# A change to a kernel

A Trainium2 kernel in Tile. Each change is traced through the code before it is run; then its result is given, and at the end why.

## The inputs

From the reference program:

~~~python
D_MODEL = 1024
BATCH = 1
SEQ = 512
DEPTH = 2
MEM_LEN = 256
GRID_W = 64
CHUNK = 128
Q_BLOCK = 128
EPS = 1e-6
GM_GROUPS = 4
GM_GROUP_DIM = 128
GM_WIDTH = GM_GROUPS * GM_GROUP_DIM
HEAD_DIM = 64
N_Q_HEADS = 8
N_KV_HEADS = 2
Q_PER_KV = N_Q_HEADS // N_KV_HEADS
ATT_WIDTH = N_Q_HEADS * HEAD_DIM
KV_WIDTH = N_KV_HEADS * HEAD_DIM
ROPE_THETA = 10000.0
MIX_WIDTH = GM_WIDTH + ATT_WIDTH
IN_WIDTH = 2 * GM_WIDTH + ATT_WIDTH + 2 * KV_WIDTH
SPLITS = (GM_WIDTH, 2 * GM_WIDTH, 2 * GM_WIDTH + ATT_WIDTH, 2 * GM_WIDTH + ATT_WIDTH + KV_WIDTH)
X_HEADS = 4
X_HEAD_DIM = D_MODEL // X_HEADS
N_EXPERTS = 16
EC_FACTOR = 2
EXPERT_FF = 1024
kernel_name = 'hybrid_gmlp_gqa_ec_encoder'
_drawn_inputs = setup_inputs
def setup_inputs(seed: int = 0) -> dict:
    key = jax.random.key(seed)
    ks = jax.random.split(key, 24)
    def nrm(k, shape, scale):
        return jax.random.normal(k, shape, jnp.float32) * scale
    def gain(k, shape):
        return 1.0 + 0.05 * jax.random.normal(k, shape, jnp.float32)
    L, D = DEPTH, D_MODEL
    return {
        'x': nrm(ks[0], (BATCH, SEQ, D), 1.0),
        'mem': nrm(ks[1], (BATCH, MEM_LEN, D), 1.0),
        'mix_norm_g': gain(ks[2], (L, D)),
        'w_in': nrm(ks[3], (L, D, IN_WIDTH), D ** -0.5),
        'gm_v_norm_g': gain(ks[4], (L, GM_WIDTH)),
        'gm_w_s': nrm(ks[5], (L, GM_GROUPS, CHUNK, CHUNK), CHUNK ** -0.5),
        'gm_b_s': gain(ks[6], (L, GM_GROUPS, CHUNK)),
        'q_norm_g': gain(ks[7], (L, HEAD_DIM)),
        'k_norm_g': gain(ks[8], (L, HEAD_DIM)),
        'branch_norm_g': gain(ks[9], (L, 2, GM_WIDTH)),
        'w_out': nrm(ks[10], (L, MIX_WIDTH, D), MIX_WIDTH ** -0.5),
        'xattn_norm_g': gain(ks[11], (L, D)),
        'mem_norm_g': gain(ks[12], (D,)),
        'xattn_w_q': nrm(ks[13], (L, D, D), D ** -0.5),
        'xattn_w_kv': nrm(ks[14], (L, D, 2 * D), D ** -0.5),
        'xattn_w_o': nrm(ks[15], (L, D, D), D ** -0.5),
        'ffn_norm_g': gain(ks[16], (L, D)),
        'w_router': nrm(ks[17], (L, D, N_EXPERTS), D ** -0.5),
        'w_gate': nrm(ks[18], (L, N_EXPERTS, D, EXPERT_FF), D ** -0.5),
        'w_up': nrm(ks[19], (L, N_EXPERTS, D, EXPERT_FF), D ** -0.5),
        'w_down': nrm(ks[20], (L, N_EXPERTS, EXPERT_FF, D), EXPERT_FF ** -0.5),
        'final_norm_g': gain(ks[21], (D,)),
    }
def setup_inputs(seed=0):
    import zlib
    import numpy as np
    out = dict(_drawn_inputs(seed))
    spreads = {}
    factors = {'xattn_norm_g': 5.971, 'mem_norm_g': 5.861, 'ffn_norm_g': 2.703}
    for name, (base, spread) in spreads.items():
        noise = np.random.default_rng([zlib.crc32(name.encode()), seed]).standard_normal(out[name].shape)
        drawn = base * np.exp(spread * noise) if base else spread * noise
        out[name] = jnp.asarray(drawn.astype(out[name].dtype))
    for name, factor in factors.items():
        out[name] = (out[name] * factor).astype(out[name].dtype)
    return out
~~~

## The kernel

This version passes the check below. Parts that the changes do not touch are left out, as marked.

~~~python
import functools
import itertools
import math
from contextlib import ExitStack
import numpy as np
import concourse.bass as bass
import concourse.mybir as mybir
F32 = mybir.dt.float32
F32R = mybir.dt.float32r
I32 = mybir.dt.int32
BF16 = mybir.dt.bfloat16
AF = mybir.ActivationFunctionType
ALU = mybir.AluOpType
AX = mybir.AxisListType
PSUM = bass.MemoryType.PSUM
P = 128
D = 1024
S = 512
L = 2
M = 256
TT = S // P
KD = D // P
NE = 16
CAP = 64
FF = 1024
NH = 8
EPS = 1e-6
def build(tc, a, out):
    nc = tc.nc
    es = ExitStack()
    ent = es.enter_context
    def pool(stack, name, bufs=1, **kw):
        return stack.enter_context(tc.tile_pool(name=name, bufs=bufs, reuse_waits="tile", **kw))
    base = pool(es, "base")
    wk = pool(es, "wk", 2)
    RD, RM = 4, 15
    kvp = pool(es, "kvp", 2, side="right")
    KV_FROM = 2
    ring, spare, loads = [None], [False], [0]
    ps = ent(tc.tile_pool(name="ps", bufs=4, space=PSUM))
    def bank(tag):
        return ps.tile([P, 512], F32, name=tag, tag=tag, bufs=4 if tag == "acc" else 2)
    turn = [0]
    def bank2():
        turn[0] ^= 1
        return bank("ms"[turn[0]])
    def slot(shape, dt, nm):
        loads[0] += 1
        if spare[0] and loads[0] % 8 == 0:
            return kvp.tile(shape, dt, name=nm, tag="k")
        return ring[0].tile(shape, dt, name=nm, tag="w")
    def load(src, b, c):
        t = slot([P, b, c], F32, "w")
        nc.sync.dma_start(t, src)
        return t
    def split_ps(p, hi, lo, col=None):
        if col is None:
            first = nc.scalar.activation(hi, p, AF.Copy)
            nc.vector.tensor_tensor(lo, p, hi.bitcast(F32), op=ALU.subtract)
        else:
            first = nc.scalar.activation(hi, p, AF.Copy, scale=col)
            nc.vector.scalar_tensor_tensor(lo, p, col, hi.bitcast(F32), op0=ALU.mult, op1=ALU.subtract)
        return first
    def mm3(o, lh, ll, rh, rl, start, stop):
        nc.tensor.matmul(o, lh, rh, start=start, stop=False)
        nc.tensor.matmul(o, lh, rl, start=False, stop=False)
        nc.tensor.matmul(o, ll, rh, start=False, stop=stop)
    def sumsq(dst, src, n):
        j = wk.tile([P, 512], BF16, name="junk", bufs=1)
        return nc.scalar.activation(j[:, 0:n], src, AF.Square, accum_out=dst)
    def rstd_from(dst, ssq, n, more=None):
        sh = list(ssq.shape)
        w = max(math.prod(sh[1:]), TT)
        if len(sh) == 2:
            v, t = (wk.tile([P, w], F32, name=nm, tag=f"{nm}{w}")[:, 0:sh[1]] for nm in ("nv", "nt"))
        else:
            v, t = (wk.tile(sh, F32, name=nm, tag=f"{nm}{w}") for nm in ("nv", "nt"))
        vec = nc.vector
        if more is None:
            vec.tensor_scalar(v, ssq, n * EPS, None, op0=ALU.add)
        else:
            vec.scalar_tensor_tensor(v, ssq, n * EPS, more, op0=ALU.add, op1=ALU.add)
        y = dst.bitcast(I32)
        vec.tensor_scalar(y, v.bitcast(I32), 1, None, op0=ALU.arith_shift_right)
# ... lines 85 to 94 left out
    def warm(n, after):
        p = bank("acc")
        for _ in range(n):
            nosync(nc.tensor.matmul(p[:, 0:P], ident, ident, start=True, stop=True), after, "fills a wait")
    def x_stats():
        return (wk.tile([P, 2, TT], F32, name="ssq_x", tag="ssq_x"), wk.tile([P, TT], F32, name="r_x", tag="r_x"))
    def half_sumsq(ssq, t, half, src=None):
        return sumsq(ssq[:, half, t:t + 1], (x if src is None else src)[:, t, half * 512:(half + 1) * 512], 512)
    def tsl(t):
        return slice(t * P, (t + 1) * P)
    def nosync(after, before, why):
        tc.add_manual_dep(after.ins, before.ins.name,
                          mybir.DependencyInfo(mybir.DependencyClass.NoSync, mybir.DependencyReason.DATA), reason=why)
    WARM = (10, (2, 1, 1, 1, 1, 1, 1, 1), 2, 1)
    x = base.tile([P, TT, D], F32, name="x")
    xin = a["x"].rearrange("(t p) d -> p t d", p=P)
    nc.sync.dma_start(x[:, 0], xin[:, 0])
    ident = base.tile([P, P], F32, name="ident")
    nc.scalar.dma_start(ident, a["cst"][:, 0:P])
    cols = base.tile([P, 80], F32, name="cols")
    nc.scalar.dma_start(cols, a["cols"])
    rkc = base.tile([P, P + 1], F32, name="rkc")
    earlier, slots = rkc[:, 0:P], rkc[:, P:]
    wrt = base.tile([P, KD, L * NE], F32, name="wrt")
    sel = base.tile([P, L, NE], F32, name="sel")
    ones = base.tile([P, 1], F32, name="ones")
    nc.vector.memset(ones, 1.0)
    ones_b = base.tile([P, 64], BF16, name="ones_b")
    nc.vector.memset(ones_b, 1.0)
    C_MIX, C_XAT, C_FFN, C_BR, C_MEM, C_BS = 0, 16, 32, 48, 64, 72
    def col(base_, l, k):
        return cols[:, base_ + l * 8 + k:base_ + l * 8 + k + 1]
    def x_transposed(hs, t, halves=(0, 1), tag=None):
        for half in halves:
            p = bank(tag) if tag else bank2()
            for kk in range(4):
                k = half * 4 + kk
                nc.tensor.transpose(p[:, tsl(kk)], x[:, t, tsl(k)], ident)
            p3 = p.rearrange("p (k s) -> p k s", k=4)
            last = split_ps(p3, hs[half][0][:, :, tsl(t)], hs[half][1][:, :, tsl(t)])
        return last
    def aT_tiles(aTp):
        return [(aTp.tile([P, 4, S], F32R, name="ah", tag="aT"), aTp.tile([P, 4, S], F32R, name="al", tag="aT"))
                for _ in range(2)]
    def stream(wp, src, c0, width, gain=None):
        kp = 2048 // width
        n = 512 // width
        v = src.rearrange("(k p) c -> p k c", p=P)
        nk = v.shape[1]
        for k0 in range(0, nk, kp):
            wt = load(v[:, k0:k0 + kp, c0:c0 + width], kp, width)
            yield from split_w(wp, wt, k0, gain)
    def split_sb(src, hi, lo, eng):
        nc.scalar.activation(hi, src, AF.Copy)
        eng.tensor_tensor(lo, src, hi.bitcast(F32), op=ALU.subtract)
    def split_w(wp, wt, k0, gain=None, eng=None):
        kp, width = wt.shape[1], wt.shape[2]
        n = 512 // width
        for s0 in range(0, kp, n):
            hi = wp.tile([P, n, width], F32R, name="wh", tag="wh")
            lo = wp.tile([P, n, width], F32R, name="wl", tag="wl")
            for i in range(n):
                if eng is not None:
                    split_sb(wt[:, s0 + i], hi[:, i], lo[:, i], eng)
                else:
                    split_ps(wt[:, s0 + i], hi[:, i], lo[:, i],
                             None if gain is None else col(gain[0], gain[1], k0 + s0 + i))
            yield [(k0 + s0 + i, hi[:, i], lo[:, i]) for i in range(n)]
    def tok_group(wp, tag, aT, src, c0, width, evac, gain=None, post=None, mids=(), by=None, parts=None):
        mids = list(mids)
        banks = [bank(tag) if tag else bank2() for _ in range(TT)]
        nk = src.shape[0] // P
        def mm(part, t):
            for k, wh, wl in part:
                h, lo = aT[k // 4]
                mm3(banks[t][:, 0:width], h[:, k % 4, tsl(t)], lo[:, k % 4, tsl(t)], wh, wl, k == 0, k == nk - 1)
        held = []
        for part in parts or stream(wp, src, c0, width, gain):
            if post is not None and part[-1][0] >= nk - 2 * len(part):
                held += part
                if part[-1][0] < nk - 1:
# ... lines 176 to 193 left out
    def kv_tiles():
        spare[0] = False
        return kvp.tile([P, KD, M], F32, name="KT", tag="k"), kvp.tile([P, 2, D], F32, name="V", tag="k")
    rm = base.tile([P, 2], F32, name="rm")
    def mem_stats(mem):
        ssm = wk.tile([P, 2, 2], F32, name="ssm")
        for t in range(2):
            for half in range(2):
                half_sumsq(ssm, t, half, mem)
        rstd_from(rm, ssm[:, 0], D, ssm[:, 1])
    def mem_scaled(mem, eng):
        for t in range(2):
            eng.tensor_scalar(mem[:, t], mem[:, t], rm[:, t:t + 1], None, op0=ALU.mult)
    def mem_turned(mem, mTs, k2):
        p = bank2()
        for i in range(2):
            for t in range(2):
                nc.tensor.transpose(p[:, tsl(i * 2 + t)], mem[:, t, tsl(2 * k2 + i)], ident)
        for i in range(2):
            k = 2 * k2 + i
            split_ps(p[:, i * M:(i + 1) * M], mTs[0][:, k], mTs[1][:, k], col(C_MEM, 0, k))
    def kv_stream(wp, l, q):
        return stream(wp, a["xattn_w_kv"][l], q * 512, 512)
    def k_group(wp, n, mTs, KT, parts):
        ac = [bank("acc") for _ in range(4)]
        for part in parts:
            for k, wh, wl in part:
                for c in range(4):
                    mm3(ac[c][:, 0:M], wh[:, tsl(c)], wl[:, tsl(c)], mTs[0][:, k], mTs[1][:, k], k == 0, k == KD - 1)
        for c in range(4):
            nc.scalar.copy(KT[:, n * 4 + c], ac[c][:, 0:M])
    def v_group(wp, n, mTs, V, parts):
        ac = [bank("acc") for _ in range(2)]
        for part in parts:
            for k, wh, wl in part:
                for c in range(2):
                    mm3(ac[c], mTs[0][:, k, tsl(c)], mTs[1][:, k, tsl(c)], wh, wl, k == 0, k == KD - 1)
        for c in range(2):
            nc.scalar.copy(V[:, c, n * 512:(n + 1) * 512], ac[c])
    class Final:
        def __init__(self):
            (a01, self.r), (b01, _) = x_stats(), x_stats()
            self.ssq = [a01[:, 0], a01[:, 1], b01[:, 0], b01[:, 1]]
            o = [slot([P, 2, D], F32, "o") for _ in range(2)]
            self.o = [o[t // 2][:, t % 2] for t in range(TT)]
        def load_gain(self):
            self.fg = slot([P, D], F32, "fg")
            nc.sync.dma_start(self.fg, a["fg"])
        def added(self, c0, cw, t):
            i = (0, 512, 768).index(c0)
            sumsq(self.ssq[i][:, t:t + 1], x[:, t, c0:c0 + cw], cw)
            if i == 2 and t in (0, TT - 1):
                self.scale(0 if t == 0 else 1, t + 1)
        def scale(self, t0, t1):
# ... lines 248 to 261 left out
    for l in range(L):
        dense = ExitStack()
        wps = ExitStack()
        wp = pool(wps, f"wp{l}", 3)
        aTp = pool(dense, f"aT{l}", 4)
        s2 = ExitStack()
        ring[0] = pool(s2, f"ringd{l}", RD, side="right")
        atp = pool(s2, f"atp{l}", 2)
        s1 = ExitStack()
        at = pool(s1, f"at{l}")
        hT = aT_tiles(aTp)
        ssq, rx = x_stats()
        kv_w = [load(a["w_in"][l].rearrange("(k p) c -> p k c", p=P)[:, 0:4, 1536:1792], 4, 256)]
        if l == 0:
            for t in range(1, TT):
                nc.sync.dma_start(x[:, t], xin[:, t])
        kv_w.append(load(a["w_in"][l].rearrange("(k p) c -> p k c", p=P)[:, 4:8, 1536:1792], 4, 256))
        if l == 0:
            nc.scalar.dma_start(rkc, a["cst"][:, P:])
# ... lines 281 to 286 left out
        rows = at.tile([P, 768], F32, name="rows")
        nc.sync.dma_start(rows, a["rows"][:, l])
        wsT = at.tile([P, 4, P], F32, name="wsT")
        nc.sync.dma_start(wsT, a["wsT"][:, l * 4:(l + 1) * 4])
        rp = at.tile([P, 2, 2, TT, 64], F32, name="rp")
# ... lines 292 to 300 left out
        qd = at.tile([P, TT, 8, 64], F32, name="qd", tag="qd")
        kd = at.tile([P, TT, 2, 64], F32, name="kd")
        vv = at.tile([P, TT, P], F32, name="vv")
        sq = wk.tile([P, TT, 10], F32, name="sq")
        def qk_in(src, dst, nh, i, t, ssq):
            r = rx[:, t:t + 1]
            s3 = src.rearrange("p (h d) -> p h d", h=nh)
            raw = at.tile([P, 8, 64], F32, name="raw", tag="rj", bufs=3)[:, 0:nh]
            nc.scalar.activation(raw, s3, AF.Copy, scale=r)
            j = at.tile([P, 8, 64], F32, name="rj", tag="rj", bufs=3)[:, 0:nh]
# ... lines 311 to 314 left out
            t1 = at.tile([P, 8, 64], F32, name="rt", tag="rj", bufs=3)[:, 0:nh]
# ... lines 316 to 322 left out
        def kv_evac(t, b):
            qk_in(b[:, 0:P], kd[:, t], 2, 1, t, sq[:, t, 8:10])
            nc.scalar.activation(vv[:, t], b[:, P:M], AF.Copy, scale=rx[:, t:t + 1])
        banks = [bank2() for _ in range(TT)]
        parts = [[], []]
        def kv_mm(half, t):
            if t == 0:
                for part in split_w(wp, kv_w[half], half * 4, gmix):
                    parts[half] += part
            for k, wh, wl in parts[half]:
                h, lo = hT[half]
                mm3(banks[t][:, 0:256], h[:, k % 4, tsl(t)], lo[:, k % 4, tsl(t)], wh, wl, k == 0, k == KD - 1)
# ... lines 335 to 345 left out
        def pair_transposed(src, h):
            p = bank("m")
            for t in range(TT):
                nc.tensor.transpose(p[:, tsl(t)], src[:, t, h:h + 2].rearrange("p h d -> p (h d)"), ident)
            return p
        HALF = (slice(0, 64), slice(64, P))
        ks = []
        def k_scaled():
            rk = wk.tile([P, TT, 2], F32, name="rk")
            rstd_from(rk, sq[:, :, 8:10], 64)
            nc.vector.tensor_tensor(kd, kd, rk[:, :, :, None].broadcast_to([P, TT, 2, 64]), op=ALU.mult)
        kp = []
        def k_stack(i):
            if i == 0:
                kp.append(pair_transposed(kd, 0))
            p, own, other = kp[0], HALF[i], HALF[1 - i]
            kh = at.tile([P, S], F32R, name="kh", bufs=2)
            kl = at.tile([P, S], F32R, name="kl", bufs=2)
            split_ps(p[own], kh[own], kl[own])
            nc.scalar.activation(kh[other], p[own], AF.Copy)
            nc.vector.tensor_tensor(kl[other], p[own], kh[own].bitcast(F32), op=ALU.subtract)
            ks.append((kh, kl))
        def rest():
            pass
        tok_group(wp, "acc", hT, w_in, 1024, 512,
                  lambda t, b: qk_in(b, qd[:, t], 8, 0, t, sq[:, t, 0:8]), gmix, post=lambda t: None,
                  mids=[rest, k_scaled, rest, functools.partial(k_stack, 0), rest, functools.partial(k_stack, 1)])
        qsc = wk.tile([P, TT, 8], F32, name="qsc")
        rstd_from(qsc, sq[:, :, 0:8], 64)
        nqsc = wk.tile([P, TT, 8], F32, name="nqsc")
        nc.vector.tensor_scalar(nqsc, qsc, -0.125, None, op0=ALU.mult)
        nc.vector.tensor_scalar(qsc, qsc, 0.125, None, op0=ALU.mult)
        ath = atp.tile([P, 4, S], F32R, name="ath", tag="a2")
        atl = atp.tile([P, 4, S], F32R, name="atl", tag="a2")
        sqs = at.tile([P, S], F32, name="sqs")
        last_exp = [None]
        def q_stack(h):
            p = pair_transposed(qd, h)
            both = []
            for i in range(2):
                own, other = HALF[i], HALF[1 - i]
                qs = at.tile([P, S], F32R, name="qs", bufs=3)
                nc.scalar.activation(qs[own], p[own], AF.Copy)
                nc.vector.tensor_tensor(qs[other], p[own], qs[own].bitcast(F32), op=ALU.subtract)
                both.append(qs)
            return both
        def probs(h, qs, t):
            kh, kl = ks[h // 4]
            s = bank("s")
            nc.tensor.matmul(s, qs[:, tsl(t)], kh, start=True, stop=False)
            nc.tensor.matmul(s, qs[:, tsl(t)], kl, start=False, stop=True)
            m = wk.tile([P, 1], F32, name="m", bufs=4)
            nc.vector.tensor_reduce(m, s, axis=AX.X, op=ALU.max)
            nb = wk.tile([P, 1], F32, name="nb", bufs=4)
            nc.vector.tensor_tensor(nb, m, nqsc[:, t, h:h + 1], op=ALU.mult)
            pt = at.tile([P, S], F32, name="P", bufs=7)
            rs = wk.tile([P, 1], F32, name="rs", bufs=4)
            last_exp[0] = nc.scalar.activation(pt, s, AF.Exp, bias=nb, scale=qsc[:, t, h:h + 1], accum_out=rs)
            ri = wk.tile([P, 1], F32, name="ri", bufs=4)
# ... lines 405 to 407 left out
        def p_transposed(Ps, kt):
            p = bank("m")
            for t in range(TT):
                nc.tensor.transpose(p[:, tsl(t)], Ps[t][:, tsl(kt)], ident)
            o = at.tile([P, S], F32, name="PT", bufs=5)
            nc.scalar.copy(o, p)
            return o
        def pv_step(pv, hp, kt, pair):
            kvh = hp // 2
            for i in range(2):
                nc.tensor.matmul(pv[i * 64:(i + 1) * 64], vv[:, kt, kvh * 64:(kvh + 1) * 64], pair[i],
                                 start=kt == 0, stop=kt == TT - 1)
        def pv_out(pv, hp):
            if hp == 0:
                nc.scalar.activation(sqs, pv, AF.Square)
            else:
                sqt = at.tile([P, S], F32, name="sqt", tag="rj", bufs=3)
                nc.scalar.activation(sqt, pv, AF.Square)
                nc.gpsimd.tensor_tensor(sqs, sqs, sqt, op=ALU.add)
            split_ps(pv, ath[:, hp], atl[:, hp], col(C_BR, l, 4 + hp))
        even, prev, qss = [], None, q_stack(0)
        for h in range(NH + 1):
            cur, PT = [], []
            hp = (h - 1) // 2
            if h > 0 and h % 2 == 0:
                pv = bank("m")
            for t in range(TT):
                if h < NH:
                    cur.append(probs(h, qss[h], t))
                if h % 2 == 1 and t == 1 and h + 1 < NH:
                    qss += q_stack(h + 1)
                if h > 0:
                    PT.append(p_transposed(prev, t))
                    if h % 2 == 0:
                        pv_step(pv, hp, t, (even[t], PT[t]))
            if h % 2 == 0 and h > 0:
                pv_out(pv, hp)
            even, prev = PT, cur
        last_exp = last_exp[0]
        v = at.tile([P, TT, S], F32, name="v")
        u = at.tile([P, TT, S], F32, name="u", tag="qd")
        ssv = wk.tile([P, TT], F32, name="ssv")
        tok_group(wp, "acc", hT, w_in, 512, 512,
                  lambda t, b: nc.vector.tensor_scalar(v[:, t], b, rx[:, t:t + 1], None, op0=ALU.mult), gmix)
        def gelu(dst, src, **kw):
            g = nc.scalar.activation(dst, src, AF.Gelu_apprx_tanh, **kw)
            nosync(g, last_exp, "one table switch")
        for t in range(TT):
            gelu(v[:, t], v[:, t])
            sumsq(ssv[:, t:t + 1], v[:, t], 512)
        tok_group(wp, "acc", hT, w_in, 0, 512, lambda t, b: gelu(u[:, t], b, scale=rx[:, t:t + 1]), gmix)
        rv = wk.tile([P, TT], F32, name="rv")
        rstd_from(rv, ssv, 512)
# ... lines 461 to 463 left out
        r_at = wk.tile([P, TT], F32, name="r_at")
# ... lines 465 to 468 left out
        def out_proj(tag, pair, r0, n, r, **kw):
            def evac(t, b):
                xs_ = x[:, t, n * 512:(n + 1) * 512]
                nc.vector.scalar_tensor_tensor(xs_, b, r[:, t:t + 1], xs_, op0=ALU.mult, op1=ALU.add)
            tok_group(wp, tag, [pair], a["w_out"][l][r0:r0 + 512], n * 512, 512, evac, **kw)
        ssg = wk.tile([P, TT], F32, name="ssg")
        r_gm = wk.tile([P, TT], F32, name="r_gm")
        gmh = aTp.tile([P, 4, S], F32R, name="gmh", tag="aT")
        gml = aTp.tile([P, 4, S], F32R, name="gml", tag="aT")
# ... lines 478 to 495 left out
        if l == 0:
            mTs = [atp.tile([P, KD, M], F32R, name="mT", tag="a2") for _ in range(2)]
# ... lines 498 to 502 left out
            KT, V = kv_tiles()
        out_proj("acc", (gmh, gml), 0, 0, r_gm)
        s3 = ExitStack()
        xb = pool(s3, f"xb{l}")
        hT = [(aTp.tile([P, 4, S], F32R, name="ah", tag="aT"), aTp.tile([P, 4, S], F32R, name="al", tag="aT")),
              (xb.tile([P, 4, S], F32R, name="ah1", tag="ah1"), xb.tile([P, 4, S], F32R, name="al1", tag="al1"))]
        ssq, rx = x_stats()
        def x1_done(half):
            def f(t):
                x_transposed(hT, t, (half,))
                half_sumsq(ssq, t, half)
            return f
# ... lines 515 to 517 left out
        xsc = wk.tile([P, TT], F32, name="xsc")
        nc.vector.tensor_scalar(xsc, rx, 1.0 / 16.0, None, op0=ALU.mult)
        nxsc = wk.tile([P, TT], F32, name="nxsc")
# ... lines 521 to 524 left out
        qh = xb.tile([P, KD, S], F32R, name="qh")
        ql = xb.tile([P, KD, S], F32R, name="ql")
        def q_group(n):
            ac = [bank("acc") for _ in range(4)]
            for part in stream(wp, a["xattn_w_q"][l], n * 512, 512, (C_XAT, l)):
                for k, wh, wl in part:
                    h, lo = hT[k // 4]
                    for c in range(4):
                        mm3(ac[c], wh[:, tsl(c)], wl[:, tsl(c)], h[:, k % 4], lo[:, k % 4], k == 0, k == KD - 1)
            for c in range(4):
                split_ps(ac[c], qh[:, n * 4 + c], ql[:, n * 4 + c])
        def scores(hp):
            Ps, kk = [], []
            for i in range(2):
                h = 2 * hp + i
                hi = xb.tile([P, 2, M], F32R, name="kh", bufs=2)
                lo = xb.tile([P, 2, M], F32R, name="kl", bufs=2)
                split_ps(KT[:, 2 * h:2 * h + 2], hi, lo)
                kk.append((hi, lo))
            for t in range(TT):
                s = bank("s")
# ... lines 546 to 550 left out
                m = wk.tile([P, 2], F32, name="m2", bufs=4)
                nc.vector.tensor_reduce(m, s.rearrange("p (i m) -> p i m", i=2), axis=AX.X, op=ALU.max)
                nb = wk.tile([P, 2], F32, name="nb2", bufs=4)
                nc.vector.tensor_scalar(nb, m, nxsc[:, t:t + 1], None, op0=ALU.mult)
                pt = xb.tile([P, 2, M], F32, name="P", bufs=8)
                rs = wk.tile([P, 2], F32, name="rs2", bufs=4)
# ... lines 557 to 559 left out
                ri = wk.tile([P, 2], F32, name="ri2", bufs=4)
                nc.vector.reciprocal(ri, rs)
                for i in range(2):
                    nc.vector.tensor_scalar(pt[:, i], pt[:, i], ri[:, i:i + 1], None, op0=ALU.mult)
                Ps.append(pt)
            return Ps
        oT = []
        def p_turned(hp, i):
            Ps = (P0, P1)[hp]
            pp = (atp.tile([P, 4, S], F32R, name="PT4", tag="a2") if l > 0 and hp == 0 else
                  xb.tile([P, 4, S], F32R, name="PT4", tag=("ah1", "al1")[i]))
            PT = []
            for mt in range(2):
# ... lines 573 to 576 left out
                split_ps(p, ph, pl)
                PT.append((ph, pl))
            return PT
        def attended(hp, i, PT, banks):
            h = 2 * hp + i
            Vh = xb.tile([P, 2, M], F32R, name="Vh", tag="kh" if l == 0 else "Vh", bufs=2 if l == 0 else 1)
            Vl = xb.tile([P, 2, M], F32R, name="Vl", tag="kl" if l == 0 else "Vl", bufs=2 if l == 0 else 1)
            split_ps(V[:, :, h * M:(h + 1) * M], Vh, Vl)
            for c in range(2):
                o = banks()
                for mt in range(2):
                    mm3(o, Vh[:, mt, tsl(c)], Vl[:, mt, tsl(c)], PT[mt][0], PT[mt][1], mt == 0, mt == 1)
                split_ps(o, oT[hp][0][:, 2 * i + c], oT[hp][1][:, 2 * i + c])
# ... lines 590 to 594 left out
        wo0 = kvp.tile([P, 4, 512], F32, name="w", tag="k")
# ... lines 596 to 600 left out
        for hp in range(2):
            oT.append((aTp.tile([P, 4, S], F32R, name="oh", tag="aT"), aTp.tile([P, 4, S], F32R, name="ol", tag="aT")))
            for i in range(2):
                if hp == 0 or not (l > 0):
                    attended(hp, i, early[i] if early else p_turned(hp, i), lambda: bank("acc"))
        def o_evac(n):
            def f(t, b):
                w = 256 if n and t == TT - 1 else 512
                for c in range(0, 512, w):
                    xs_ = x[:, t, n * 512 + c:n * 512 + c + w]
                    nc.vector.tensor_tensor(xs_, b[:, c:c + w], xs_, op=ALU.add)
            return f
        def first_o(mids=()):
            wo1 = load(w_o.rearrange("(k p) c -> p k c", p=P)[:, 4:8, 0:512], 4, 512)
            tok_group(wp, "acc", oT, w_o, 0, 512, o_evac(0), mids=mids, by=4,
                      parts=itertools.chain(split_w(wp, wo0, 0), split_w(wp, wo1, 4)))
        if l > 0:
            turned = {}
            mids = []
            for i in range(2):
                mids.append(lambda i=i: turned.update({i: p_turned(1, i)}))
                mids.append(lambda i=i: attended(1, i, turned[i], bank2))
            first_o(mids)
        s3.close()
        s2.close()
        rst = ExitStack()
        ring[0] = pool(rst, f"ringm{l}", RM, side="right")
        spare[0] = True
        if not (l > 0):
            first_o()
        ssq, rx = x_stats()
        plg, pl = bank("s"), bank("s")
        pl = pl[:, 0:2 * TT * NE].rearrange("p (h t e) -> p h t e", h=2, t=TT)
        lgA = wk.tile([P, TT, NE], F32, name="lgA", bufs=1)
        xt2 = pool(dense, f"x2t{l}", 2)
        x2t = {}
        def x2_transposed(t, half):
            x2t[t, half] = xt2.tile([P, 4, P], F32, name="x2t")
            nq = 2 if half and t == TT - 1 else 1
            w = 4 // nq
            for q in range(nq):
# ... lines 642 to 645 left out
                if nq == 2:
                    dst = wk.tile([P, 1], F32, name="m", bufs=4) if q == 0 else ssq[:, 1, t:t + 1]
                    j = wk.tile([P, 512], BF16, name="junk", bufs=1)[:, 0:w * P]
# ... lines 649 to 657 left out
        def x2_logits(t, half):
            for kk in range(4):
                pe[0] = nc.tensor.matmul(plg[kk * 32:(kk + 1) * 32, tsl(t)], wrt[:, half * 4 + kk], x2t[t, half][:, kk],
                                         start=True, stop=True)
            if half == 1:
                lgp[t] = (xt2.tile([P, P], F32, name="lgp", bufs=1) if t < TT - 1 else
                          xt2.tile([P, 4, P], F32, name="lg3", tag="x2t")[:, 0])
                nc.scalar.copy(lgp[t], plg[:, tsl(t)])
            elif t == TT - 1:
                lgp[0] = xt2.tile([P, 4, P], F32, name="lg0", tag="x2t")
                nc.scalar.copy(lgp[0], plg.rearrange("p (t s) -> p t s", t=TT))
        def x2_summed(t, half):
            pe[0] = nc.tensor.matmul(pl[:, half, t], lgp[t] if half else lgp[0][:, t], sel[:, l], start=True, stop=True)
        def half0_summed():
            for t in range(TT):
                x2_summed(t, 0)
            nc.scalar.copy(lgA, pl[:, 0])
        def x2_done(t):
            x2_transposed(t, 1)
            if t > 1:
                x2_summed(t - 2, 1)
            if t > 0:
                x2_logits(t - 1, 1)
        mids = [(0, 0), (0, 1), (1, 0), (0, 2), (1, 1), (0, 3), (1, 2), (1, 3)]
        tok_group(wp, "acc", oT, a["xattn_w_o"][l], 512, 512, o_evac(1), post=x2_done,
                  mids=[functools.partial((x2_transposed, x2_logits)[f], t, 0) for f, t in mids] + [half0_summed])
        x2_logits(TT - 1, 1)
        x2_summed(TT - 2, 1)
        x2_summed(TT - 1, 1)
        dense.close()
        wps.close()
        mo = ExitStack()
        ext = pool(mo, f"ext{l}", 2)
        mp = pool(mo, f"mo{l}")
        lg = mp.tile([P, TT, NE], F32, name="lg", tag="hs0")
        sm = wk.tile([P, TT], F32, name="sm")
        aff = mp.tile([P, TT, NE // 2, 3], F32, name="aff")
        def bc(v):
            return v[:, :, None].broadcast_to([P, TT, NE])
        last = rstd_from(rx, ssq[:, 0], D, ssq[:, 1])
        nosync(nc.vector.tensor_tensor(lg, pl[:, 1], lgA, op=ALU.add), last, "ready later")
        nc.vector.tensor_reduce(sm, lg, axis=AX.X, op=ALU.max)
        nc.vector.tensor_tensor(lg, lg, bc(sm), op=ALU.subtract)
        nc.vector.tensor_tensor(lg, lg, bc(rx), op=ALU.mult)
        nc.scalar.activation(lg, lg, AF.Exp)
        nc.vector.tensor_reduce(sm, lg, axis=AX.X, op=ALU.add)
        nc.vector.reciprocal(sm, sm)
        nc.vector.tensor_tensor(aff[:, :, :, 1:3], lg.rearrange("p t (r e) -> p t r e", e=2),
                                sm[:, :, None, None].broadcast_to([P, TT, NE // 2, 2]), op=ALU.mult)
        nc.gpsimd.tensor_copy(aff[:, :, :, 0:1], rx[:, :, None, None].broadcast_to([P, TT, NE // 2, 1]))
        cnt, oSs = {}, {}
        def rank_rows(pr):
            ab = [mp.tile([P, S], F32, name="ab", tag=f"hs{e}") for e in range(2)]
            n = 2 if pr == 0 else 1
            for e in range(2):
                for h in range(n):
                    p, w = bank2(), TT // n
                    for t in range(h * w, (h + 1) * w):
                        pe[0] = nc.tensor.transpose(p[:, tsl(t - h * w)],
                                                    aff[:, t, pr, 1 + e:2 + e].broadcast_to([P, P]), ident)
                    (nc.vector.tensor_copy if h and e == 0 else nc.scalar.copy)(
                        ab[e][:, h * w * P:(h + 1) * w * P], p[:, 0:w * P])
            return ab
        last_oS, last_xg = [None], [None]
        def rank_compare(pr, e, ab):
            res = []
            for j in range(TT):
                c = mp.tile([P, S + P], BF16, name="cmp", bufs=4)
                own = aff[:, j, pr, 1 + e:2 + e]
                w = (j + 1) * P
                nc.vector.tensor_scalar(c[:, 0:w], ab[e][:, 0:w], own, None, op0=ALU.is_lt)
                if w < S:
                    nc.vector.tensor_scalar(c[:, w:S], ab[e][:, w:S], own, None, op0=ALU.is_le)
                if pr == 0 and e == 0 and j < 3:
                    if j == 0:
                        tie = mp.tile([P, 3, P], BF16, name="tie", tag="xkl", bufs=2)
                        for i in range(3):
                            nc.gpsimd.tensor_scalar(tie[:, i], ab[e][:, tsl(i)], aff[:, i, pr, 1 + e:2 + e], None,
                                                    op0=ALU.is_equal)
                        nc.gpsimd.tensor_tensor(tie, tie, earlier[:, None, :].broadcast_to([P, 3, P]), op=ALU.mult)
                    res.append((c[:, 0:S], tie[:, j]))
                else:
                    nc.vector.scalar_tensor_tensor(c[:, S:], ab[e][:, tsl(j)], own, earlier,
                                                   op0=ALU.is_equal, op1=ALU.mult)
                    res.append((c[:, 0:S], c[:, S:]))
            return res
        def rank_count(pr, e, cs, fill=()):
            if e == 0:
                cnt[pr] = bank2()
            o = cnt[pr][e * 64:(e + 1) * 64]
            for j, (c, _) in enumerate(cs):
                if fill:
                    warm(fill[e * 4 + j], pe[0])
                pe[0] = nc.tensor.matmul(o, ones_b, c, start=j == 0, stop=False)
            for j, (_, c) in enumerate(cs):
                pe[0] = nc.tensor.matmul(o[:, tsl(j)], ones_b, c, start=False, stop=j == TT - 1)
            if e == 1:
                oSs[pr] = mp.tile([P, S], F32R, name="oS", bufs=2)
                p = cnt.pop(pr)
                for h in range(2 if pr == 0 else 1):
                    hs_ = slice(h * M, S if pr else (h + 1) * M)
                    last_oS[0] = nc.vector.tensor_scalar(oSs[pr][:, hs_], p[:, hs_], slots, None, op0=ALU.is_equal)
        wg_, wu_, wd_ = a["w_gate"][l], a["w_up"][l], a["w_down"][l]
        def wload(src, e, k0, c0, cw=512, kw=4):
            return load(src[e].rearrange("(k p) c -> p k c", p=P)[:, k0:k0 + kw, c0:c0 + cw], kw, cw)
        def first_load(src, k0, c0):
            if not xs and c0 > 0 and k0 == 6:
                t = ext.tile([P, 2, 2, 512], F32, name="w", tag="x")
            else:
                t = slot([P, 2, 2, 512], F32, "w")
            for e in range(2):
                nc.sync.dma_start(t[:, e], src[e].rearrange("(k p) c -> p k c", p=P)[:, k0:k0 + 2, c0:c0 + 512])
            return t
        rsl = mp.tile([P, 8], F32, name="rsl")
        gx = mp.tile([P, 8], F32, name="gx")
        def slot_scalars(pr, oG):
            p = bank2()
            for t in range(TT):
                nc.tensor.matmul(p[:, 0:3], oG[:, t].bitcast(F32), aff[:, t, pr], start=t == 0, stop=t == TT - 1)
            nc.vector.tensor_copy(rsl[:, pr:pr + 1], p[:, 0:1])
            for e in range(2):
                sl = slice(e * 64, (e + 1) * 64)
                nc.vector.tensor_copy(gx[sl, pr:pr + 1], p[sl, 1 + e:2 + e])
        def gather(pr, src):
            split = {}
            def split_tokens(c):
                f = slice(c * M, (c + 1) * M)
                split[c] = []
                early = pr == 0 and c == 1
                for i in range(2):
                    kw = [dict(tag=f"hT{i}"), dict(tag=f"hs{i}")] if early else [dict(bufs=2)] * 2
                    xkh = mp.tile([P, 2, M], F32R, name="xkh", **kw[0])
                    xkl = mp.tile([P, 2, M], F32R, name="xkl", **kw[1])
                    hi = nc.scalar.activation(xkh, src[i][:, :, f], AF.Copy)
                    eng = nc.vector if early else nc.gpsimd
                    lo = eng.tensor_tensor(xkl, src[i][:, :, f], xkh.bitcast(F32), op=ALU.subtract)
                    if early:
                        nosync(lo, last_oS[0], "not waited for yet")
                    elif pr == 0 and c == 2:
                        nosync(hi, last_xg[0], "not waited for yet")
                    split[c].append((xkh, xkl))
            if pr == 0:
                split_tokens(0)
                split_tokens(1)
            oG = mp.tile([P, TT, P], F32R, name="oG")
            n = 2 if pr == 0 else 1
            for h in range(n):
                p, w = bank2(), TT // n
                for t in range(w):
                    pe[0] = nc.tensor.transpose(p[:, tsl(t)], oSs[pr][:, tsl(h * w + t)].bitcast(F32), ident)
                nc.scalar.copy(oG[:, h * w:(h + 1) * w], p[:, 0:w * P].rearrange("p (t s) -> p t s", t=w))
            if pr == 0:
                warm(WARM[3], pe[0])
            xT = mp.tile([P, KD, P], F32, name="xT")
            def gathered(c, between=None):
                if c not in split:
                    split_tokens(c)
                p = bank2()
                for t in range(TT):
                    xkh, xkl = split[c][t // 2]
                    nc.tensor.matmul(p[:, 0:M], oG[:, t], xkh[:, t % 2], start=t == 0, stop=False)
                    nc.tensor.matmul(p[:, 0:M], oG[:, t], xkl[:, t % 2], start=False, stop=t == TT - 1)
                    if between is not None and t == 2:
                        between()
                xg = mp.tile([P, M], F32, name="xg", **(dict(tag="cmp", bufs=4) if pr == 0 and c == 1 else {}))
                last_xg[0] = nc.scalar.copy(xg, p[:, 0:M])
                return xg
            def turned(c, xg):
                p = bank2()
                for i in range(2):
                    nc.tensor.transpose(p[:, tsl(i)], xg[:, tsl(i)], ident)
                g2 = cols[:, C_FFN + l * 8 + 2 * c:C_FFN + l * 8 + 2 * c + 2]
                nc.vector.tensor_tensor(xT[:, 2 * c:2 * c + 2], p[:, 0:M].rearrange("p (i s) -> p i s", i=2),
                                        g2[:, :, None].broadcast_to([P, 2, P]), op=ALU.mult)
            def step(c, more=None):
                xg = gathered(c)
                if more is None:
                    return turned(c, xg)
                turned(more, gathered(more, lambda: turned(c, xg)))
            return oG, xT, step
        warm(WARM[0], pe[0])
        ab = rank_rows(0)
        for e in range(2):
            cs = rank_compare(0, e, ab)
            rank_count(0, e, cs, WARM[1])
        warm(WARM[2], pe[0])
        oG, xT, step = gather(0, (x[:, 0:2], x[:, 2:4]))
        xs = []
        plan = {}
        def planned(step, f, *args):
            plan.setdefault(divmod(step, 8), []).append(functools.partial(f, *args))
        if l + 1 < L:
            kv = {}
            def kv_start():
                kv["out"] = kv_tiles()
                kv["mT"] = [slot([P, KD, M], F32R, "mT") for _ in range(2)]
                kv["hi"], kv["lo"] = (slot([P, KD, M], F32R, "wkv") for _ in range(2))
                kv["mem"] = load(mem_src, 2, D)
            def kv_load(u):
                v = a["xattn_w_kv"][l + 1].rearrange("(k p) c -> p k c", p=P)
                kv["w"] = load(v[:, :, u * M:(u + 1) * M], KD, M)
            def kv_split(k0):
                for k in range(k0, k0 + 4, 2):
                    split_ps(kv["w"][:, k:k + 2], kv["hi"][:, k:k + 2], kv["lo"][:, k:k + 2])
            def kv_products(u):
                mh, ml = kv["mT"]
                ac = [bank("acc") for _ in range(2)]
                for k in range(KD):
                    wh, wl = kv["hi"][:, k], kv["lo"][:, k]
                    for c in range(2):
                        if u < 4:
                            mm3(ac[c][:, 0:M], wh[:, tsl(c)], wl[:, tsl(c)], mh[:, k], ml[:, k], k == 0, k == KD - 1)
                        else:
                            mm3(ac[c][:, 0:M], mh[:, k, tsl(c)], ml[:, k, tsl(c)], wh, wl, k == 0, k == KD - 1)
                for c in range(2):
                    dst = kv["out"][0][:, 2 * u + c] if u < 4 else kv["out"][1][:, c, (u - 4) * M:(u - 3) * M]
                    nc.scalar.copy(dst, ac[c][:, 0:M])
            step0 = 8 * KV_FROM
            planned(step0, kv_start)
            planned(step0 + 1, lambda: mem_scaled(kv["mem"], nc.gpsimd))
            for k2 in range(KD // 2):
                planned(step0 + 2 + k2, lambda k2: mem_turned(kv["mem"], kv["mT"], k2), k2)
            for u in range(8):
                planned(step0 + 4 + 4 * u, kv_load, u)
                planned(step0 + 5 + 4 * u, kv_split, 0)
                planned(step0 + 6 + 4 * u, kv_split, 4)
                planned(step0 + 7 + 4 * u, kv_products, u)
        for pr in range(NE // 2):
            ee = (2 * pr, 2 * pr + 1)
            rs1 = rsl[:, pr:pr + 1]
            q = pr + 1
            todo = [[] for _ in range(9)]
            rr, cc, gg = [], {}, []
            def later(i, f, *args):
                todo[i].append(functools.partial(f, *args))
            if q < NE // 2:
                later(0, lambda: rr.extend(rank_rows(q)))
                for e in range(2):
                    later(e, lambda e: cc.update({e: rank_compare(q, e, rr)}), e)
                    later(e + 1, lambda e: rank_count(q, e, cc[e]), e)
                later(3, lambda: gg.extend(gather(q, xs)))
                for c in range(4):
                    later(4 + c, lambda c: gg[2](c), c)
                later(7, lambda: slot_scalars(q, gg[0]))
            mm = [None]
            def between(i):
                with tc.issue_after(mm[0].ins):
                    for f in todo[i] + plan.get((pr, i), []):
                        f()
            hTs = [None, None]
            def hidden(n, ga, ua):
                hs = mp.tile([P, 512], F32, name="hs", tag=f"hs{n}")
                nc.scalar.activation(hs, ga, AF.Silu, scale=rs1)
                nc.vector.scalar_tensor_tensor(hs, ua, rs1, hs, op0=ALU.mult, op1=ALU.mult)
                return hs
            def hidden_transposed(n, hs):
                p = bank2()
                for j in range(4):
                    nc.tensor.transpose(p[:, tsl(j)], hs[:, tsl(j)], ident)
                hTs[n] = mp.tile([P, 4, P], F32, name=f"hT{n}")
                nc.vector.tensor_copy(hTs[n], p.rearrange("p (j s) -> p j s", j=4))
            def scatter(c0, cw, y):
                yh = mp.tile([P, 512], F32R, name="yh", tag="xkh", bufs=2)[:, 0:cw]
                yl = mp.tile([P, 512], F32R, name="yl", tag="xkl", bufs=2)[:, 0:cw]
                split_ps(y, yh, yl, gx[:, pr:pr + 1])
                def add():
                    for t in range(TT):
                        o = bank2()[:, 0:cw]
                        nc.tensor.matmul(o, oSs[pr][:, tsl(t)], yh, start=True, stop=False)
                        nc.tensor.matmul(o, oSs[pr][:, tsl(t)], yl, start=False, stop=True)
                        xs_ = x[:, t, c0:c0 + cw]
                        nc.vector.tensor_tensor(xs_, o, xs_, op=ALU.add)
                        if final is not None:
                            final.added(c0, cw, t)
                return add
            hss = []
            for n in range(2):
                acc = [bank("acc") for _ in range(2)]
                for k0 in (0, 4):
# ... lines 937 to 942 left out
                    for i, (gi, ks, ws) in enumerate(parts):
                        if pr == 0 and n == 0 and i % 2 == 0:
                            if k0 + i == 0:
                                step(0, 1)
                            elif k0 > 0:
                                step(k0 // 2 + i // 2)
                        for k in ks:
                            for e in range(2):
                                w = ws[:, e, k - ks[0]] if pr == 0 else ws[e][:, k - ks[0]]
                                mm[0] = nc.tensor.matmul(acc[gi][e * 64:(e + 1) * 64], xT[:, k, e * 64:(e + 1) * 64], w,
                                                         start=k == 0, stop=k == KD - 1)
                    if n == 1 and k0 == 0:
                        hidden_transposed(0, hss[0])
                    between(2 * n + k0 // 4)
                    if pr == 0 and n == 0 and k0 == 4:
                        slot_scalars(0, oG)
                    if pr == 0 and n == 1 and k0 == 4:
                        for i in range(2):
                            xs.append(ext.tile([P, 2, D], F32, name="xs", tag="x"))
                            nc.scalar.copy(xs[i], x[:, 2 * i:2 * i + 2])
                hss.append(hidden(n, *acc))
            parts = ((0, 512), (512, 512)) if q < NE // 2 else ((0, 512), (512, 256), (768, 256))
            final = Final() if q == NE // 2 and l + 1 == L else None
            for n, (c0, cw) in enumerate(parts):
                y = bank("acc")[:, 0:cw]
                for k0, kw in ((0, 4), (4, 4)) if n < 2 else ((0, 4), (4, 2), (6, 2)):
                    wd = [wload(wd_, ee[e], k0, c0, cw, kw) for e in range(2)]
                    for k in range(k0, k0 + kw):
                        for e in range(2):
                            mm[0] = nc.tensor.matmul(y[e * 64:(e + 1) * 64], hTs[k // 4][:, k % 4, e * 64:(e + 1) * 64],
                                             wd[e][:, k - k0], start=k == 0, stop=k == KD - 1)
                    if n == 0 and k0 == 0:
                        hidden_transposed(1, hss[1])
                    if n < 2:
                        between(4 + 2 * n + k0 // 4)
                    if n > 0 and k0 == 0:
                        add()
                if final is not None and n + 1 == len(parts):
                    final.load_gain()
                add = scatter(c0, cw, y)
            add()
            between(8)
            if gg:
                oG, xT, step = gg
            oSs.pop(pr)
        mo.close()
        rst.close()
        if l + 1 < L:
            KT, V = kv["out"]
    es.close()
_BIG = ("w_in", "w_out", "xattn_w_q", "xattn_w_kv", "xattn_w_o", "w_gate", "w_up", "w_down")
def host_arrays(inp):
    f = np.float32
    g = {k: np.asarray(v) for k, v in inp.items()}
    arr = {k: np.ascontiguousarray(g[k]) for k in _BIG}
    arr["x"] = np.ascontiguousarray(g["x"].reshape(S, D))
    arr["mem"] = np.ascontiguousarray(g["mem"].reshape(M, D))
    def cols(v):
        return v.reshape(-1, P).T
    arr["cols"] = np.ascontiguousarray(np.concatenate(
        [cols(g["mix_norm_g"]), cols(g["xattn_norm_g"]), cols(g["ffn_norm_g"]), cols(g["branch_norm_g"]),
         cols(g["mem_norm_g"]), cols(g["gm_b_s"])], axis=1))
    qk = []
    for l in range(L):
        for v in (g["q_norm_g"][l], g["k_norm_g"][l]):
            qk += [v, v.reshape(32, 2)[:, ::-1].reshape(64)]
    row = np.stack([np.concatenate([g["gm_v_norm_g"][l]] + qk[4 * l:4 * l + 4]) for l in range(L)])
    arr["rows"] = np.ascontiguousarray(np.broadcast_to(row, (P,) + row.shape))
    arr["fg"] = np.ascontiguousarray(np.broadcast_to(g["final_norm_g"], (P, D)))
    arr["wsT"] = np.ascontiguousarray(g["gm_w_s"].transpose(3, 0, 1, 2).reshape(P, L * 4, P))
    arr["wrt"] = np.ascontiguousarray(g["w_router"].reshape(L, KD, P, NE).transpose(2, 1, 0, 3).reshape(P, KD, L * NE))
    arr["sel"] = np.ascontiguousarray(np.tile(np.eye(32, dtype=f), (4, 1)).reshape(P, L, NE))
    t = np.arange(S)
# ... lines 1016 to 1025 left out
def kernel(**inputs):
# ... lines 1027 to 1029 left out
    arr = host_arrays(inputs)
    nc = bacc.Bacc("TRN2", target_bir_lowering=False, num_devices=1)
    a = {k: nc.dram_tensor("i_" + k, v.shape, mybir.dt.from_np(v.dtype), kind="ExternalInput").ap()
         for k, v in arr.items()}
    out = nc.dram_tensor("o_x", (S, D), F32, kind="ExternalOutput").ap()
# ... lines 1035 to 1039 left out
~~~

## The check

Each version is built for the chip and then run in the instruction-level simulator with its race detector on. The run must end, and the outputs must be finite and agree with the reference within bounds. A version can fail by a data race, a semaphore race, a deadlock, NaN or inf, wrong values, a read of memory that it has not written, or a refusal by the build. The simulator fills memory that was never written with NaN and refuses most reads of bytes that still belong to an earlier tile. Tile gives a tile its slot at its first write; tiles of one tag take their slots in the order in which the code first writes them, while other ready work may be reordered; a deadlock over slots is found when the kernel is built.

## Change 1, to the kernel above

~~~diff
--- before.py
+++ after.py
@@ -36,7 +36,7 @@
     RD, RM = 4, 15
     kvp = pool(es, "kvp", 2, side="right")
     KV_FROM = 2
-    ring, spare, loads = [None], [False], [0]
+    ring, spare, more, loads = [None], [False], [None], [0]
     ps = ent(tc.tile_pool(name="ps", bufs=4, space=PSUM))
     def bank(tag):
         return ps.tile([P, 512], F32, name=tag, tag=tag, bufs=4 if tag == "acc" else 2)
@@ -46,6 +46,8 @@
         return bank("ms"[turn[0]])
     def slot(shape, dt, nm):
         loads[0] += 1
+        if more[0] is not None and loads[0] % 18 == 0:
+            return more[0].tile(shape, dt, name=nm, tag="w")
         if spare[0] and loads[0] % 8 == 0:
             return kvp.tile(shape, dt, name=nm, tag="k")
         return ring[0].tile(shape, dt, name=nm, tag="w")
@@ -688,6 +690,7 @@
         wps.close()
         mo = ExitStack()
         ext = pool(mo, f"ext{l}", 2)
+        ex1 = pool(mo, f"ex{l}")
         mp = pool(mo, f"mo{l}")
         lg = mp.tile([P, TT, NE], F32, name="lg", tag="hs0")
         sm = wk.tile([P, TT], F32, name="sm")
@@ -718,11 +721,17 @@
                     (nc.vector.tensor_copy if h and e == 0 else nc.scalar.copy)(
                         ab[e][:, h * w * P:(h + 1) * w * P], p[:, 0:w * P])
             return ab
-        last_oS, last_xg = [None], [None]
+        last_oS, last_xg, scratch = [None], [None], []
         def rank_compare(pr, e, ab):
             res = []
+            if pr == 0 and e == 0:
+                scratch.append(ex1.tile([P, 8 * S], BF16, name="cmp", tag="w"))
             for j in range(TT):
-                c = mp.tile([P, S + P], BF16, name="cmp", bufs=4)
+                if pr == 0:
+                    i = (e * TT + j) % 6 * (S + P)
+                    c = scratch[0][:, i:i + S + P]
+                else:
+                    c = mp.tile([P, S + P], BF16, name="cmp", tag=("xkh", "xkl")[j % 2], bufs=2)
                 own = aff[:, j, pr, 1 + e:2 + e]
                 w = (j + 1) * P
                 nc.vector.tensor_scalar(c[:, 0:w], ab[e][:, 0:w], own, None, op0=ALU.is_lt)
@@ -799,7 +808,7 @@
             if pr == 0:
                 split_tokens(0)
                 split_tokens(1)
-            oG = mp.tile([P, TT, P], F32R, name="oG")
+            oG = mp.tile([P, TT, P], F32R, name="oG", **(dict(tag="oS", bufs=2) if pr == 0 else dict(tag="hs0")))
             n = 2 if pr == 0 else 1
             for h in range(n):
                 p, w = bank2(), TT // n
@@ -819,7 +828,8 @@
                     nc.tensor.matmul(p[:, 0:M], oG[:, t], xkl[:, t % 2], start=False, stop=t == TT - 1)
                     if between is not None and t == 2:
                         between()
-                xg = mp.tile([P, M], F32, name="xg", **(dict(tag="cmp", bufs=4) if pr == 0 and c == 1 else {}))
+                xg = (wk.tile([P, M], F32, name="xg", tag="junk", bufs=1) if pr == 0 and c != 1 else
+                      mp.tile([P, M], F32, name="xg", tag="hs1"))
                 last_xg[0] = nc.scalar.copy(xg, p[:, 0:M])
                 return xg
             def turned(c, xg):
@@ -842,6 +852,7 @@
             rank_count(0, e, cs, WARM[1])
         warm(WARM[2], pe[0])
         oG, xT, step = gather(0, (x[:, 0:2], x[:, 2:4]))
+        more[0] = ex1
         xs = []
         plan = {}
         def planned(step, f, *args):
@@ -985,6 +996,7 @@
             if gg:
                 oG, xT, step = gg
             oSs.pop(pr)
+        more[0] = None
         mo.close()
         rst.close()
         if l + 1 < L:
~~~

### Trace

1. The diff, in order.
 - `more` is a new one-element list beside `loads`.
 - `slot` sends each load with `loads[0] % 18 == 0` to `more[0]`, tag "w", when that is set.
 - `ex1` is a new pool in `mo`, one buffer by default.
 - `scratch` holds one [P, 4096] BF16 tile in `ex1`. For `pr == 0`, `rank_compare` slices it; for `pr > 0`, the `cmp` tiles move from their own tag (4 buffers) to tags "xkh" and "xkl" (2 buffers each).
 - `oG` moves to tag "oS" (pr 0) or "hs0" (later pairs).
 - `xg` moves to `wk` tag "junk" (pr 0, c != 1) or to `mp` tag "hs1".
 - `more[0]` becomes `ex1` after the first gather and `None` before `mo.close()`.

2. Space. Added: 4096 × 2 = 8192 bytes in `ex1`. Removed: `cmp` 4 × 640 × 2 = 5120, `oG` 512 × 4 = 2048, `xg` 256 × 4 = 1024, which is 8192 together. The shared tags do not grow: `cmp` needs 1280 bytes against the 2048 of `xkh`, and the junk tile is 512 × 2 = 1024, exactly one `xg`. The sum is unchanged.

3. Scratch slices. Does reuse of a slice lose data? `(e * TT + j) % 6 * 640` gives 0, 640, ..., 3200 for the first six, ending at 3840 of 4096; e=1, j=2 returns to 0 and j=3 to 640. These overwrite the slices of e=0, j=0 and 1, whose reader is `rank_count(0, 0, ...)`, called before `rank_compare(0, 1, ab)`. The tile is the same, so the write-after-read is tracked. For e=0, j < 3 the tie columns `c[:, S:]` stay unwritten, and `res` takes `tie[:, j]` instead. This closes.

4. `ex1` as an extra load slot. A routed load is at most 8 KiB: [P,2,2,512], [P,4,512] and [P,8,256] F32 all give 8192 bytes. It waits for `scratch`, whose last readers are the `rank_count(0, 1)` matmuls, before the expert loop. `more[0] = None` precedes the pool's close. `Final` slots also come from `slot`, inside the same layer. That closes on the printed lines.

5. `oG` in "oS". Tag order is oSs[0], oG(0), oSs[1]. oSs[1] needs the slot of oG(0), since oSs[0] is needed until the last `add()`. The last reader of oG(0) is `slot_scalars(0, oG)` at n=0, k0=4; `rank_count(1, 1)` comes at `between(2)`, later. For oG(1) in "hs0": the pair's `hs0` is read by `hidden_transposed(0, ...)` before `between(2)`, oG is written at `between(3)`, read through `between(7)`, and `ab` takes hs0 at the next `between(0)`. The order is consistent.

6. `xg` in "hs1". For later pairs, `hs1` is read by `hidden_transposed(1, ...)` just before `between(4)`, where the first `xg` is written. Each `xg` is read by `turned` in the same step. For pr 0, c=1, the early `xkl` of c=1 in "hs1" is read in `gathered(1)` before its `xg` is copied. For the others, the junk tile in `wk` is written and read in passing. No cycle shows here.

7. `cmp` in "xkh"/"xkl" for a steady pair, q = 3 say. `between(0)` writes four tiles: j=0, 2 in xkh and j=1, 3 in xkl. `todo[1]` is [`rank_count(q, 0)`, `rank_compare(q, 1)`], so the count of e=0 reads them before e=1 needs the slots. `rank_count(q, 1)` follows at `between(2)`, and the token splits begin only at `between(4)`. Earlier `yh`/`yl` are read by the final `add()` of the preceding pair. Nothing sits between the compare and its count.

8. The same tags at pr = 0, where gather 0 is still running. First writes in tag "xkh", in code order:
 - `split_tokens(0)`: two tiles, both slots. `split_tokens(1)` is early and uses hT0, hT1, hs0, hs1.
 - n=0, k0=0: `step(0, 1)` reads split 0 and split 1. Then `between(0)` runs `rank_rows(1)` and `rank_compare(1, 0, rr)`: `cmp` j=0 and j=2 take both slots after split 0 is released.
 - n=0, k0=4: `step(k0 // 2 + i // 2)` with i=0 is `step(2)`. `gathered(2)` finds `c not in split` and calls `split_tokens(2)`: two more xkh tiles with `bufs=2`.
 - `between(1)`, after the k0=4 matmuls: `rank_count(1, 0, cc[0])`, the reader of those `cmp` tiles.
 So is the slot for split 2 freed in time?

9. Following that dependence. xkh of split 2 needs the slot of `cmp` j=0, released only after the matmul `nc.tensor.matmul(o, ones_b, c, ...)` of `rank_count(1, 0)`. Could the scheduler bring that matmul forward, since its operands are ready? It is traced inside `with tc.issue_after(mm[0].ins)`, and at `between(1)` `mm[0]` is the last matmul of n=0, k0=4, which multiplies `xT[:, k, ...]` with k = 7. That column of xT is written by `turned(3, ...)`, after `gathered(3)`, whose tokens are split after those of c=2 in the same tag; the k = 4, 5 columns likewise need `turned(2, ...)`.

10. The cycle written out: `split_tokens(2)` waits for a slot held by `cmp` of (1, 0); that waits for `rank_count(1, 0)`; that is ordered behind `mm[0]`; `mm[0]` needs xT from `gathered(3)`; `gathered(3)` needs xkh of c=3, which follows xkh of c=2. The tag's first-write order forbids moving split 2 ahead of the `cmp` tiles. The xkl tag closes the same ring with j=1 and 3. Lines 937 to 942, the start of this loop, are left out, but the printed `k=0..KD-1` loop with `xT[:, k]` fixes the dependence. In the old text `cmp` had its own tag of four, and the xkh slots were free for split 2; only the `xg` of c=1 shared that tag, and it was written before `between(0)`.

11. Weighing. Scratch, space, `oG`, `xg` and the extra load slot close. The compare tiles placed in the token-split tags during pair 0 form a wait cycle independent of timing, made unavoidable by the `issue_after` edge. It should be met at scheduling, when the kernel is built, before any value is computed. The forecast is a deadlock over slots.

Verdict before the run: it deadlocks (chance of passing: 4 in 100).

### Result

The version deadlocked.

~~~text
DeadlockException: Deadlock detected!
Tile xs_4177 (needed by I-4178, InstTensorCopy from kernel.py::973) is waiting for a slot of tag 'x' of pool 'ext0' (bufs=2); all of that tag's slots are held by w_4147, w_4150.
Tile xkh_3997 (needed by I-3999, InstActivation from kernel.py::800) is waiting for a slot of tag 'xkh' (without tag= or offset=, a tile's tag is its name) of pool 'mo0' (bufs=2); all of that tag's slots are held by cmp_3970, cmp_3978.
Tile w_4389 (needed by I-4390, InstDMACopy from kernel.py::56) is waiting for a slot of tag 'w' (without tag= or offset=, a tile's tag is its name) of pool 'ex0' (bufs=1); all of that tag's slots are held by w_3994.
Tile w_4436 (needed by I-4437, InstDMACopy from kernel.py::56) is waiting for a slot of tag 'w' (without tag= or offset=, a tile's tag is its name) of pool 'ringm0' (bufs=15); all of that tag's slots are held by w_3985, w_3988, w_3991, w_4141, w_4144, w_4185, w_4187, w_4227, w_4229, w_4267, w_4318, w_4320, w_4383, w_4385, w_4387.
Tile w_4532 (needed by I-4533, InstDMACopy from kernel.py::56) is waiting for a slot of tag 'k' of pool 'kvp' (bufs=2); all of that tag's slots are held by w_4269, w_4438.
If the tiles on a line above must be live at the same time, raise bufs= for their tag or give some of them another tag.
  line 1047, in kernel: with tile.TileContext(nc) as tc:
~~~

## Trying a fix

Step 10 found it: `xkh_3997` (kernel.py::800) is split 2, waiting for `cmp_3970` and `cmp_3978`. One repair is to supply room outside `xkh`/`xkl` until pair 1's counts. The idle slices of `scratch` suffice, provided that routed loads, such as `w_3994` in `ex0`, begin after those counts.

~~~diff
--- before.py
+++ after.py
@@ -728,5 +728,5 @@
                 scratch.append(ex1.tile([P, 8 * S], BF16, name="cmp", tag="w"))
             for j in range(TT):
-                if pr == 0:
+                if pr < 2:
                     i = (e * TT + j) % 6 * (S + P)
                     c = scratch[0][:, i:i + S + P]
@@ -853,5 +853,4 @@
         warm(WARM[2], pe[0])
         oG, xT, step = gather(0, (x[:, 0:2], x[:, 2:4]))
-        more[0] = ex1
         xs = []
         plan = {}
@@ -969,4 +968,5 @@
                         slot_scalars(0, oG)
                     if pr == 0 and n == 1 and k0 == 4:
+                        more[0] = ex1
                         for i in range(2):
                             xs.append(ext.tile([P, 2, D], F32, name="xs", tag="x"))
~~~

Pair 1's comparisons no longer take a token-split slot, so split 2 needs only split 0 to be released. `scratch` is last read by `rank_count(1, 1)` at `between(2)`, and routing starts after `between(3)`. No bytes are added; the load counter keeps its phase, while `w_3994` returns to the ring of 15. The remaining risk is a slot cycle in the moved `oG` or `xg`, or a long-lived routed tile; code order speaks against both. Chance of passing: 85 in 100.

The patched version passed the check.

The run confirms the cause and that `scratch` serves pair 1 too; it was not run on a chip. The patch cures the fault for the check. It gives up the use of `ex1` for loads until after `between(3)` of pair 0, and the move of pair 1's comparisons to the shared tags. Its return of `w_3994` to the ring rests on left-out loads, so it is likely only. No hunk was tested alone.

## Why change 1 failed

The rule is Tile's: tiles of one tag are first written in code order, so when every slot of a tag is held by a tile with a reader ordered behind the next waiter, no slot is released. Here `issue_after` fixes the reader behind a matmul that needs the waiter's result.

On a chip. The build stops while the instructions are being ordered, so no program exists and nothing reaches a chip.

The trace in hindsight. The forecast of the trace was right, by the real cause; steps 8 to 10 decided it. Recounted: the removed space is 5120 + 2048 + 1024 = 8192 bytes, equal to the new scratch tile; slice reuse starts at e=1, j=2 (6 % 6 = 0). Step 10 said that lines 937 to 942 are left out; the printed `k == KD - 1` bound and the result support its reading. The "xkl" half of the ring is not shown by the message. The edge that step 11 names is not the only one: `cnt[pr] = bank2()` for pair 1 comes after the `bank2()` tiles of `gathered(2)` and `gathered(3)`, so the first-write order of the bank tags also puts the count behind those splits. The patched version keeps the moves of `oG` and `xg` in steps 5 and 6, and they raise no fault there.

To carry over. When tiles move into a tag that another stage uses, list all first writes of that tag in code order for the first pair as well as a steady one, and check that before each of them some slot of the tag is free or held by a tile whose readers are not ordered behind that write. Edges such as `issue_after` count as part of that order.
